# A change to a kernel

A Trainium2 kernel in Tile. Each change is traced through the code before it is run; then its result is given, and at the end why.

## The inputs

From the reference program:

~~~python
D_MODEL = 2048
BATCH = 1
SEQ = 256
DEPTH = 1
DEC_BATCH = 8
DEC_SEQ = 4
PAST_LEN = 2048
PAGE_SIZE = 128
EXPAND = 2
D_MIX = EXPAND * D_MODEL
D_RET = D_MIX // 2
D_RWKV = D_MIX - D_RET
RET_HEADS = 8
RET_HEAD_DIM = D_RET // RET_HEADS
RWKV_HEAD_DIM = 64
RWKV_HEADS = D_RWKV // RWKV_HEAD_DIM
DECAY_LORA = max(32, int(round(1.8 * math.sqrt(D_RWKV) / 32)) * 32)
A_LORA = DECAY_LORA
RET_CHUNK = 128
ROPE_THETA = 10000.0
NORM_EPS = 1e-6
GN_EPS = 1e-5
RWKV_GN_EPS = 64e-5
RET_Q = 0
RET_K = RET_Q + D_RET
RET_V = RET_K + D_RET
RET_G = RET_V + D_RET
RW_R = RET_G + D_RET
RW_K = RW_R + D_RWKV
RW_V = RW_K + D_RWKV
RW_G = RW_V + D_RWKV
RW_WD = RW_G + D_RWKV
RW_AD = RW_WD + DECAY_LORA
N_IN = RW_AD + A_LORA
N_SHIFT = 3 * D_RWKV + DECAY_LORA + A_LORA
kernel_name = 'hymba_retention_rwkv7_adaln_step'
_first_inputs = setup_inputs
_narrow_inputs = setup_inputs
~~~

The reference program's inputs, by name, type and shape:

~~~text
x_prompt: float32 [1, 256, 2048]
x_sample: float32 [8, 4, 2048]
c_prompt: float32 [1, 2048]
c_sample: float32 [8, 2048]
state_ret: float32 [1, 8, 8, 256, 256]
state_rwkv: float32 [1, 8, 32, 64, 64]
state_shift: float32 [1, 8, 2048]
norm_w: float32 [1, 2048]
w_ada: float32 [1, 2048, 6144]
b_ada: float32 [1, 6144]
w_in: float32 [1, 2048, 16576]
mu_shift: float32 [1, 6336]
w0_decay: float32 [1, 2048]
w2_decay: float32 [1, 96, 2048]
a0: float32 [1, 2048]
a2: float32 [1, 96, 2048]
k_k: float32 [1, 2048]
k_a: float32 [1, 2048]
r_k: float32 [1, 32, 64]
ln_x_w: float32 [1, 2048]
ln_x_b: float32 [1, 2048]
w_out: float32 [1, 4096, 2048]
final_norm_w: float32 [2048]
~~~

## The kernel

This version passes the check below. Parts that the changes do not touch are left out, as marked.

~~~python
import math
from contextlib import ExitStack
import numpy as np
import concourse.bass as bass
import concourse.tile as tile
from concourse import mybir
from concourse._compat import with_exitstack
F32 = mybir.dt.float32
F32R = mybir.dt.float32r
AF = mybir.ActivationFunctionType
ALU = mybir.AluOpType
AX = mybir.AxisListType
PSUM = bass.MemoryType.PSUM
P = 128
D = 2048
KT = D // P
TP = 256
NB = 8
TS = 4
NS = NB * TS
NR = TP + NS
C_PREV = 0
C_PR = NB
C_SM = NB + TP
NH = NB + NR
RH = 8
WH = 32
LORA = 96
C_SHIFT = (8192, 10240, 12288)
C_RWG = 14336
C_LORA = 16384
CH = 32
HB = CH // 2
NC = TP // CH
LAMBDA = math.exp(-0.5)
def _consts():
# ... lines 37 to 39 left out
    def add(name, a):
        a = np.asarray(a, np.float32)
        full = np.zeros((P, int(np.prod(a.shape[1:]))), np.float32)
        full[: a.shape[0]] = a.reshape(a.shape[0], -1)
        parts.append((name, full))
    inv = (10000.0 ** (-np.arange(P) / P)).astype(np.float32)
    pos = np.concatenate([np.arange(TP), np.tile(2048 + np.arange(TS), NB)]).astype(np.float32)
# ... lines 47 to 52 left out
    same = (s // TS) == (t // TS)
# ... lines 54 to 67 left out
    live = (p % 32) < 8
# ... lines 69 to 85 left out
CONSTS, CW = _consts()
CFIRST = CW["cos"][0]
GAM = [1.0 - 2.0 ** (-5.0 - h) for h in range(RH)]
# ... lines 89 to 96 left out
):
# ... lines 98 to 100 left out
    MUL, ADD, SUB = ALU.mult, ALU.add, ALU.subtract
    ctx.enter_context(tc.manual_schedule())
    cp = ctx.enter_context(tc.tile_pool(name="cp", bufs=1))
    wp = ctx.enter_context(tc.tile_pool(name="wp", bufs=1))
    pacc = ctx.enter_context(tc.tile_pool(name="pacc", bufs=3, space=PSUM))
    ptp = ctx.enter_context(tc.tile_pool(name="ptp", bufs=3, space=PSUM))
    pch = ctx.enter_context(tc.tile_pool(name="pch", bufs=2, space=PSUM))
    yp = ctx.enter_context(tc.tile_pool(name="yp", bufs=1))
    mx = ctx.enter_context(tc.tile_pool(name="mx", bufs=1))
    rw_ctx = ctx.enter_context(ExitStack())
    rwp = rw_ctx.enter_context(tc.tile_pool(name="rw", bufs=1))
    hp_ctx = ctx.enter_context(ExitStack())
    hp_ = hp_ctx.enter_context(tc.tile_pool(name="hp", bufs=1, side="right"))
    def tps(name):
        return ptp.tile([P, 512], F32, tag="tp", name=name)
    def mm(out, lhsT, rhs, start=True, stop=True):
        T.matmul(out, lhsT, rhs, start=start, stop=stop)
    def mm4(out, lhsT, rhs):
        four[0] = True
        T.matmul(out, lhsT, rhs, start=True, stop=True)
        four[0] = False
    def tt(eng, out, in0, in1, op):
        eng.tensor_tensor(out=out, in0=in0, in1=in1, op=op)
    def stt(out, in0, scalar, in1, op0, op1):
        V.scalar_tensor_tensor(out=out, in0=in0, scalar=scalar, in1=in1, op0=op0, op1=op1)
    def ts(eng, out, in0, s1, s2, op0, op1=None):
        if op1 is None:
            eng.tensor_scalar(out=out, in0=in0, scalar1=s1, scalar2=None, op0=op0)
        else:
            eng.tensor_scalar(out=out, in0=in0, scalar1=s1, scalar2=s2, op0=op0, op1=op1)
    def act(out, in_, func, scale=1.0, bias=0.0):
        S.activation(out=out, in_=in_, func=func, bias=bias, scale=scale)
    c9 = lambda t: t.rearrange("p (c t) -> p c t", t=CH)
    bb = lambda t: t.rearrange("p (b t) -> p b t", t=TS)
    r128 = lambda ap: ap.rearrange("a (n f) -> (a n) f", f=P)
    quad = lambda h, i: slice(64 * h + 32 * i, 64 * h + 32 * i + 32)
    hs2 = [slice(0, 64), slice(64, 128)]
    ha2 = [slice(0, 32), slice(64, 96)]
    cst0 = cp.tile([P, CFIRST], F32, name="cst0")
    cst1 = cp.tile([P, CONSTS.shape[1] - CFIRST], F32, name="cst1")
    def K(name):
        o, n = CW[name]
        return cst0[:, o:o + n] if o < CFIRST else cst1[:, o - CFIRST:o - CFIRST + n]
    idn = K("ident")
    y = yp.tile([P, 32, NR], F32, name="y")
    yf = y.rearrange("p a b -> p (a b)")
    pt1 = cp.tile([P, P], F32, name="pt1")
    pt2 = cp.tile([P, 96], F32, name="pt2")
    der = cp.tile([P, 48 + 64], F32, name="der")
    modG = cp.tile([P, KT, 9], F32, name="modG")
    modS = rwp.tile([P, 32, 9], F32, tag="on", name="modS")
    cT = cp.tile([P, 9 * KT + 32], F32, name="cT")
    nhalf = cp.tile([P, 18], F32, name="nhalf")
    mul = cp.tile([LORA, 4], F32, name="mul")
    twd = cp.tile([LORA, NR], F32, name="twd")
    tad = cp.tile([LORA, NR], F32, name="tad")
    HS = rwp.tile([P, KT, 9], F32, tag="itmp", name="HS")
    Hhi = hp_.tile([P, KT, NH], F32R, name="Hhi")
    Hlo = hp_.tile([P, KT, NH], F32R, name="Hlo")
    class Ctx:
        def __init__(self):
            self.done, self.urgent, self.dep = {}, False, 0.0
        def ready(self):
            return max(self.done.values(), default=0.0)
    clk = {"PE": 0.0, "DVE": 0.0, "ACT": 0.0, "POOL": 0.0, "DMA": 0.0}
    cur = [Ctx()]
    LAT = 0.2
    SAME = 0.12
    def account(eng, cost):
        c = cur[0]
        t = max([clk[eng], clk["PE"]] + [v if e != eng else v - LAT + c.dep for e, v in c.done.items() if eng != "PE"])
        clk[eng] = t + cost
        if eng == "PE":
            recent.append((t, cost * weight[0]))
        c.done[eng] = t + cost + LAT
    def free(ap):
        n = 1
        for d in ap.shape[1:]:
            n *= d
        return n
# ... lines 181 to 195 left out
    def c_dve(name, a, k):
        if name == "scalar_tensor_tensor" and not isinstance(k["scalar"], float):
            return (free(k["out"]) / 0.96 + 128) * 1e-3
        return (free(k["in_"] if name == "tensor_reduce" else a[1] if name == "bn_stats" else (k["out"] if "out" in k else a[0])) / 0.96 + 62) * 1e-3
    def c_act(name, a, k):
        return (free(k["out"] if "out" in k else a[0]) * 0.94 + 100) * 1e-3
    def c_pool(name, a, k):
        n = free(k["out"] if "out" in k else a[0])
        if k.get("op") == ALU.pow:
            pow_end[0] = max(clk["POOL"], cur[0].ready()) + n * 0.182
        return (n * (182 if k.get("op", k.get("op0")) == ALU.pow else 2.2) + 70) * 1e-3
    class Eng:
        def __init__(self, name, e, cost):
            self.name, self.e, self.cost = name, e, cost
        def __getattr__(self, n):
            f = getattr(self.e, n)
            def g(*a, **k):
                account(self.name, self.cost(n, a, k))
                return f(*a, **k)
            return g
    V, S = Eng("DVE", nc.vector, c_dve), Eng("ACT", nc.scalar, c_act)
    G, T = Eng("POOL", nc.gpsimd, c_pool), Eng("PE", nc.tensor, c_pe)
    active, flags = [], {}
    pow_end = [0.0]
    IY = 1
    SP = 99
    SPC = 1.2
    BM = 0.8
    PM = 1.5
    def pool_free():
        return max(clk["POOL"], pow_end[0] + PM)
    LIM = {"DVE": 2, "ACT": 2}
    EARLY = 0.4
    SOON = 1.5
    def spawn(gen, delay=0):
        active.append([gen, Ctx(), clk["PE"] + 0.7 * delay, None, None])
    THR = 0
    WIN = 3.4
    recent = []
    def load_of_pe():
        since = clk["PE"] - WIN
        while recent and recent[0][0] < since:
            recent.pop(0)
        return sum(c for _, c in recent) / WIN
    PART, CHAIN = "part", "chain"
    HOLD = 0.8
    def tick(all_=False, parted=False):
        held = []
# ... lines 244 to 260 left out
    def step(item):
        old, cur[0] = cur[0], item[1]
        item[4] = None
        try:
            item[3] = next(item[0])
        except StopIteration:
            active.remove(item)
        cur[0] = old
    def flag(name):
        flags[name] = cur[0].ready()
    def wait(*names):
        while not all(n in flags for n in names):
            yield
        cur[0].done["flag"] = max(flags[n] for n in names)
        yield
    def pace(us=0.7):
        cur[0].done["DMA"] = clk["PE"] + us
        yield
    def dma(us):
        clk["DMA"] = max(clk["DMA"], clk["PE"]) + us
        return clk["DMA"] + 2.2
    def drain(*names):
        n0 = 0
        while not all(n in flags for n in names):
            tick(True)
            clk["PE"] += 0.2
            n0 += 1
            assert n0 < 20000, (names, [(i[0].__name__, i[0].gi_frame.f_lineno) for i in active], sorted(map(str, flags)))
    RAW, SPL, AHEAD, GR = 6, 4, 3, 3
    blocks = []
    PB = 0.3
    VC = 1.0
    HOL = 0
    SLK = 1
    ADA_TAGS = ("b4", "vkt", "s0b", "s0b", "AR", "BKt", "SC", "BK", "UV", "XR")
    class Block:
        def __init__(self, src, slots, after=None, before=None, is_split=True, width=512):
            self.src, self.slots, self.after = src, slots, ({} if after is None else after)
            self.before, self.is_split, self.width = before, is_split, width
            self.raw = self.hi = self.lo = None
            self.step, self.free, self.ticks, self.tag, self.at = 0, 1e9, 1, None, (0, 2)
        def load(self):
            if self.tag is None:
                self.raw = wp.tile([P, 512], F32, tag="raw", name="raw", bufs=RAW)
            else:
                self.raw = mx.tile([P, 1024], F32, tag=self.tag, name="raw", bufs=ADA_TAGS.count(self.tag))
            k = self.src.shape[0] // P
            load(out=self.raw[:, :self.width].rearrange("p (k c) -> p k c", k=k),
                 in_=self.src.rearrange("(k p) c -> p k c", p=P))
            self.there = dma(self.width * 1.43e-3)
        def prep(self, step, slack=False):
# ... lines 312 to 316 left out
            if step == 0:
                self.hi = wp.tile([P, 512], F32R, tag="hi", name="whi", bufs=SPL)
                S.copy(self.hi[:, a], self.raw[:, a])
            else:
                self.lo = wp.tile([P, 512], F32R, tag="lo", name="wlo", bufs=SPL)
# ... lines 322 to 325 left out
    def wblocks(src, ncol, kgroups, widths, rhs, n, evacs, before=None, spare=None, kc=2, merge=True):
# ... lines 327 to 329 left out
        for ki, k0 in enumerate(kgroups):
# ... lines 331 to 342 left out
            def slot(part, ki=ki):
                for b, k, j, k2, kind in part:
                    w, o = widths[j], sum(widths[:j])
                    first = k == kgroups[0] and kind == 0
                    if first:
                        pool, tag = {"ch": (pch, "ch"), "tp": (ptp, "tp")}.get(spare[j] if spare else "", (pacc, "acc"))
                        accs[j] = pool.tile([P, 512], F32, tag=tag, name="acc2" if spare else "acc")
                    a = slice(k2 * ncol + o, k2 * ncol + o + w)
                    rh, rl = rhs(k)
                    mm(accs[j][:w, :n], (b.lo if kind == 2 else b.hi)[:, a], rl if kind == 1 else rh,
                       start=first, stop=(ki == last and k2 == kc - 1 and kind == 2))
# ... lines 354 to 362 left out
    def feed(n):
        while loaded[0] < n:
            b = blocks[loaded[0]]
            q, lim = ring.setdefault(b.tag, []), RAW if b.tag is None else ADA_TAGS.count(b.tag)
            if len(q) >= lim and q[-lim].free > clk["PE"] + HOL:
                break
            q.append(b)
            b.load()
            loaded[0] += 1
# ... lines 372 to 408 left out
    def ada_blocks(n):
# ... lines 410 to 412 left out
        for kb in range(nb):
# ... lines 414 to 418 left out
            def slot(kb=kb, blk=blk):
                k0 = per * kb
                if k0 == 0 or per == 2 and kb % 2 == 0:
                    box["ps"] = tps("adaps")
# ... lines 423 to 429 left out
                if kb == (1 if per == 2 else nb - 1):
# ... lines 431 to 433 left out
                    box["sb"] = mx.tile([P, 256], F32, tag="adasb", name="adasb")
# ... lines 435 to 460 left out
    c9h = [mx.tile([9, 1024], F32, tag=t, name="c9") for t in ("AR", "BKt")]
# ... lines 462 to 468 left out
    pr1 = mx.tile([P, P], F32, tag="kf", name="pr1")
    pr2 = mx.tile([96, P], F32, tag="khi", name="pr2")
# ... lines 471 to 490 left out
    for i in range(2):
        th = mx.tile([9, 1024], F32, tag="SC", name="th")
        act(th, c9h[i], AF.Tanh, scale=0.5)
        stt(c9h[i], th, 1.0, c9h[i], ADD, MUL)
    ps = tps("cps")
# ... lines 496 to 498 left out
    ps = tps("pps")
# ... lines 500 to 503 left out
    st = cp.tile([P, 4], F32, name="st")
    st2 = cp.tile([P, 4], F32, name="st2")
    G.memset(st, 1.0)
    G.memset(st2, 1.0)
    for i, a in enumerate((xt[0], xt[1], xs)):
        n = a.shape[0]
        for hh, acc in enumerate((st, st2)):
            junk = mx.tile([P, 1024], F32, tag="BK" if hh else "UV", name="junk")
# ... lines 512 to 517 left out
    ps = tps("pps2")
# ... lines 519 to 524 left out
    def hnorm(k):
        f = slice(k * P, (k + 1) * P)
        ps = tps("hps")
# ... lines 528 to 531 left out
        hf = rwp.tile([P, NH], F32, tag="wc", name="hf", bufs=2)
# ... lines 533 to 541 left out
    def h_gen(k):
        yield from wait(("ada", k // 2), ("ada", 8 + k // 2))
        hnorm(k)
        yield
        flag(("h", k))
    def mixed(acc, dst, w, mu, omu):
        act(dst[:w], acc[:w, C_PR:NH], AF.Identity, scale=omu)
        stt(dst[:w, 1:TP], acc[:w, C_PR:C_SM - 1], mu, dst[:w, 1:TP], MUL, ADD)
        dv, sv = bb(dst[:w, TP:NR]), bb(acc[:w, C_SM:NH])
        stt(dv[:, :, 1:TS], sv[:, :, 0:TS - 1], mu, dv[:, :, 1:TS], MUL, ADD)
        stt(dv[:, :, 0], acc[:w, 0:NB], mu, dv[:, :, 0], MUL, ADD)
    def w_tile(name, tag="wc"):
        return rwp.tile([P, NH], F32, tag=tag, name=name, bufs=2)[:, 0:NR]
    def silu2(dst, ps):
        t = w_tile("sgt")
        act(t, ps, AF.Tanh, scale=0.5)
        act(dst, ps, AF.Copy, scale=0.5)
        stt(dst, t, 1.0, dst, ADD, MUL)
    shift_rhs = lambda k: (Hhi[:, k, :], Hlo[:, k, :])
    plain_rhs = lambda k: (Hhi[:, k, C_PR:NH], Hlo[:, k, C_PR:NH])
    KG = tuple(range(0, KT, 2))
    def in_group(c0, shift, evacs, before=None, ncol=256, widths=(P, P), spare=None, merge=True):
        return wblocks(w_in[0, :, c0:c0 + ncol], ncol, KG, widths, shift_rhs if shift else plain_rhs,
                       NH if shift else NR, evacs, before, spare, merge=merge)
    def lora_evac(j, acc):
        dst = (twd, tad)[j]
        mixed(acc, dst, LORA, mul[:, j:j + 1], mul[:, 2 + j:3 + j])
        if j == 0:
            act(twd, twd, AF.Tanh)
        else:
            flag("lora")
    eps_ = []
    for i in range(2):
        ep = rwp.tile([P, NC, 33], F32, name=f"ep{i}")
        es = rwp.tile([P, NB, 5], F32, name=f"es{i}")
# ... lines 577 to 579 left out
    keep = rwp.tile([P, NR], F32, name="keep")
# ... lines 581 to 583 left out
    def shift_gen():
        for g in range(4):
            ps = tps("shp")
            for i in range(4):
                T.transpose(ps[0:9, i * P:(i + 1) * P], HS[:, 4 * g + i, :], idn)
            so = mx.tile([9, 512], F32, tag="b4", name="sho")
            S.copy(so, ps[0:9, :])
            yield
            store(out=shift_p[0, :, g * 512:(g + 1) * 512], in_=so[0:1, :])
            store(out=shift_s[0, :, g * 512:(g + 1) * 512], in_=so[1:9, :])
            yield
    def rwkv_blocks(q):
        f0 = 256 * q
        PT = [2 * q, 2 * q + 1]
        B = {"q": q}
# ... lines 599 to 604 left out
        def before():
            if q > 0:
                drain(("bk", q - 1))
            B["w2"] = w2 = rwp.tile([LORA, 2, 256], F32, tag="w2", name="w2")
            load(out=w2[:, 0, :], in_=w2_decay[0, :, f0:f0 + 256])
            load(out=w2[:, 1, :], in_=a2[0, :, f0:f0 + 256])
            B["w2t"] = clk["PE"] + 6.0
            B["em"] = rwp.tile([P, 2, NR], F32, tag="em", name="em")
            B["ta"] = rwp.tile([P, 2, NR], F32, tag="ta", name="ta")
            B["dec"] = [rwp.tile([P, 16], F32, tag=f"dec{p}", name="dec", bufs=2) for p in range(2)]
            spawn(lora_gen(), 4)
            spawn(main_gen())
        def load_state():
            spawn(state_gen())
        def state_gen():
            if q > 0:
                yield from wait(("out", q - 1, 0), ("out", q - 1, 1))
            B["s0r"] = []
            for p in range(2):
                s0r = rwp.tile([P, NB, 2, 32], F32, tag=f"s0r{p}", name="s0r")
# ... lines 625 to 636 left out
        def evac(what):
            def f(j, acc):
                if what == "g":
                    silu2(sg[:, j, :], acc[:, :NR])
                else:
                    i = "rkv".index(what)
                    if what != "r" and j == 0:
                        if q > 0:
                            drain(("bps", q - 1))
                        B[what + "w"] = rwp.tile([P, 2, NR], F32, tag=what + "w", name=what + "w")
# ... lines 647 to 652 left out
        def lora_gen():
            w2, em, ta = B["w2"], B["em"], B["ta"]
            cur[0].done["DMA"] = B["w2t"]
            yield
            yield from wait("lora")
            if q > 0:
                yield from wait(("bps", q - 1))
            t1s = []
            for p in range(2):
# ... lines 662 to 684 left out
        def main_gen():
            em, ta = B["em"], B["ta"]
            cur[0].urgent = q == 7
            yield from wait(("k", q))
            kw = B["kw"]
            yield
# ... lines 691 to 693 left out
            for p in range(2):
                sq = w_tile("sq", "wa")
                act(sq, kw[:, p], AF.Square, scale=kkc(p))
                sqs.append(sq)
            yield
# ... lines 699 to 702 left out
            yield
            yield from wait(("la", q))
            if q > 1:
                yield from wait(("ops", q - 2))
            ar = mx.tile([P, 2, 9, 2, CH], F32, tag="BK" if q % 2 else "AR", name="AR")
            AR = [ar[:, p] for p in range(2)]
            for p in range(2):
                ep, es = eps_[p]
                stt(AR[p][:, 0:8, 0, :], c9(kkn[p][:, 0:TP]), -1.0, ep[:, :, 0:32], MUL, MUL)
                stt(bb(AR[p][:, 8, 0, :]), bb(kkn[p][:, TP:NR]), -1.0, es[:, :, 0:4], MUL, MUL)
                yield
            kps = []
            for p in range(2):
                kp = w_tile("kp", "wb")
                act(kp, ta[:, p], AF.Identity, scale=kah(p), bias=kaq(p))
                stt(ta[:, p], ta[:, p], 1.0, kkn[p], ADD, MUL)
                kps.append(kp)
                yield
                tt(V, kp, kp, kw[:, p], MUL)
            yield from wait(("r", q))
            for p in range(2):
                ep, es = eps_[p]
                tt(V, AR[p][:, 0:8, 1, :], c9(r[:, p, 0:TP]), ep[:, :, 1:33], MUL)
                tt(V, bb(AR[p][:, 8, 1, :]), bb(r[:, p, TP:NR]), es[:, :, 1:5], MUL)
                yield
            if q < 7:
                BK = [y[:, o:o + 2, :].rearrange("p a b -> p (a b)").rearrange("p (c a t) -> p c a t", a=2, t=CH)
                      for o in (14, 30)]
            else:
                yield from wait(("ops", q - 1))
                bk = mx.tile([P, 2, 9, 2, CH], F32, tag="AR", name="BK")
                BK = [bk[:, p] for p in range(2)]
            for p in range(2):
                stt(BK[p][:, :, 0, :], c9(ta[:, p]), 0.5, c9(em[:, p]), MUL, MUL)
                tt(V, BK[p][:, :, 1, :], c9(kps[p]), c9(em[:, p]), MUL)
                yield
                stt(kps[p], r[:, p], rkc(p), kps[p], MUL, MUL)
            flag(("bk", q))
            if 0 < q < 7:
                yield from wait(("ops", q - 1))
            BKt = mx.tile([P, 2, 9, 64], F32, tag="BKt", name="BKt")
            SC = mx.tile([P, 2, 9, 64], F32, tag="SC", name="SC")
            UV = mx.tile([P, 2, 9, 64], F32, tag="UV", name="UV")
            B.update(AR=AR, BKt=BKt, SC=SC, UV=UV)
# ... lines 747 to 749 left out
            scps, sc8 = [pch.tile([P, 512], F32, tag="ch", name="scp") for p in range(2)], [tps("scp") for p in range(2)]
            for c in range(9):
                for p in range(2):
                    for h in range(2):
                        o = hs2[h ^ p]
                        t = scps[p][o, 64 * c:64 * c + 64] if c < 8 else sc8[p][o, 0:64]
                        mm4(t, flat(BK[p][hs2[h], c]), flat(AR[p][hs2[h], c]))
            for p in range(2):
                tt(V, SC[:, p, 0:8, :], scps[p].rearrange("p (c t) -> p c t", t=64),
                   mk[:, 0:64].unsqueeze(1).to_broadcast([P, 8, 64]), MUL)
                tt(V, SC[:, p, 8, :], sc8[p][:, 0:64], mk[:, 64:128], MUL)
            yield from pace(SPC)
            B["zt"] = mx.tile([P, 1056], F32, tag="b4", name="zt")
            spawn(inv_gen(), 1)
            spawn(turn_gen(BK, BKt))
            yield from wait(("v", q))
            spawn(bonus_gen(kps))
            vw = B["vw"]
            yield from wait(("turn", q))
            V.transpose(UV[:, 0, :, 32:64], c9(vw[:, 0, :]))
            yield
            for h in range(2):
                S.copy(UV[quad(h, 1), 0, :, 0:32], UV[quad(h, 0), 0, :, 32:64])
            yield
            tq = rwp.tile([P, NR], F32, tag="tq", name="tq")
            V.transpose(tq, vw[:, 1])
            yield
            for h in range(2):
                for i in range(2):
                    S.copy(UV[quad(1 - h, 1), 1, :, 32 * i:32 * i + 32], c9(tq)[quad(h, i)])
                yield
            if q > 0:
                yield from wait(("xr", q - 1))
            XR = mx.tile([P, 2, 9, 64], F32, tag="XR", name="XR")
            B["XR"] = XR
            yield PART
            avps, av8 = [pch.tile([P, 512], F32, tag="ch", name="avp") for p in range(2)], tps("avp")
            for p in range(2):
                for c in range(9):
                    for h in hs2:
                        v = slice(h.start + 32, h.stop)
                        t = avps[p][h, 64 * c:64 * c + 64] if c < 8 else av8[h, 64 * p:64 * p + 64]
                        mm(t, SC[v, p, c, :], UV[v, p, c, :])
            for p in range(2):
                act(XR[:, p, 0:8, :].rearrange("p c k -> p (c k)"), avps[p], AF.Copy, scale=K("amask"))
            act(XR[:, :, 8, :], av8[:, 0:128].rearrange("p (a k) -> p a k", a=2), AF.Copy, scale=K("amask"))
            yield from pace(SPC)
            yield from wait(("inv", q), ("bkt", q))
            spawn(sample_gen(), 2)
            yield from chain_gen()
            cur[0].urgent = q == 7
            yield from wait(("smp", q), ("bps", q))
            yield from out_gen()
        def head_sum(src, dst, norm=False):
            hsum = rwp.tile([P, 2, 9], F32, tag="hsum", name="hsum")
            hsh = rwp.tile([P, 2, 9], F32, tag="hsh", name="hsh")
            for p in range(2):
                tq = rwp.tile([P, NR], F32, tag="tq", name="tq")
                V.transpose(tq, src[p])
                V.tensor_reduce(out=hsum[:, p], in_=c9(tq), axis=AX.X, op=ADD)
            for b in range(4):
                V.tensor_copy(hsh[32 * b:32 * b + 32], hsum[32 * (b ^ 1):32 * (b ^ 1) + 32])
            tt(V, hsum, hsum, hsh, ADD)
            if norm:
                ts(V, hsum, hsum, 1e-24, None, ALU.max)
                yield
                tt(G, hsum, hsum, nhalf[:, 0:18].rearrange("p (a c) -> p a c", a=2), ALU.pow)
            yield
            for p in range(2):
                V.transpose(dst(p), hsum[:, p].unsqueeze(2).to_broadcast([P, 9, CH]))
        def bonus_gen(kps):
            vw = B["vw"]
            yield from head_sum(kps, lambda p: yd(p))
            for p in range(2):
                tt(V, yd(p), yd(p), vw[:, p], MUL)
                yield
            flag(("bps", q))
        def turn_gen(BK, BKt):
            T2 = B["UV"][:, 1]
            for a in range(2):
                s = slice(32 * a, 32 * a + 32)
                V.transpose(T2[:, :, s], BK[1][:, :, a, :])
                V.transpose(BKt[:, 0, :, s], BK[0][:, :, a, :])
                yield
            for h in range(2):
                for i in range(2):
                    for a in range(2):
                        S.copy(BKt[quad(1 - h, a), 1, :, 32 * i:32 * i + 32], T2[quad(h, i), :, 32 * a:32 * a + 32])
                    yield
            flag(("turn", q))
            for h in range(2):
                low, high = BKt[quad(h, 0), 0, :, 32:64], BKt[quad(h, 1), 0, :, 0:32]
                sw = c9(B["zt"][96:128, 0:288])
                S.copy(sw, low)
                S.copy(low, high)
                S.copy(high, sw)
                yield
            flag(("bkt", q))
        def inv_gen():
            SC = B["SC"]
# ... lines 850 to 858 left out
            itmp = rwp.tile([P, 256], F32, tag="itmp", name="itmp")
# ... lines 860 to 869 left out
            for j in range(1, HB - 1):
                n = HB - 1 - j
                shape = [32, 2, n, j]
                tv = itmp[32:64, :2 * n * j].rearrange("b (a i s) -> b a i s", a=2, s=j)
                tt(V, tv, diag[:, :, j + 1:, j:j + 1].to_broadcast(shape), diag[:, :, j:j + 1, 0:j].to_broadcast(shape), MUL)
                tt(V, diag[:, :, j + 1:, 0:j], diag[:, :, j + 1:, 0:j], tv, ADD)
                if j % IY == 0:
                    yield
            cur[0].dep = 0.0
            V.transpose(xr_.rearrange("t s b -> t (s b)"), x3[:, :, 0:HB].rearrange("b t s -> b s t"))
            V.transpose(xt_.rearrange("s t b -> s (t b)"), xbf)
            B["WT"] = WT = rwp.tile([P, 2, NC, CH], F32, tag="WT", name="WT")
            MR = rwp.tile([P, 2 * NC, HB], F32, tag="MR", name="MR")
            wv = WT.rearrange("s p c t -> s (p c) t")
            yield
            for h in range(2):
                S.copy(MR[ha2[h]], xr_[:, :, 16 * h:16 * h + 16].rearrange("t s b -> t b s"))
            for h in range(2):
                S.copy(wv[ha2[h]], xt_[:, :, 16 * h:16 * h + 16].rearrange("s t b -> s b t"))
            yield PART
            ps = tps("iva")
            for i in range(2 * NC):
                for a in ha2:
                    mm(ps[a, HB * i:HB * i + HB], SC[a, i // NC, i % NC, 0:CH], MR[a, i, :])
            S.copy(itmp[0:32], ps[0:32, 0:256])
            V.tensor_copy(itmp[64:96], ps[64:96, 0:256])
            yield PART
            ps = tps("ivb")
            for i in range(2 * NC):
                for a in ha2:
                    mm(ps[a.start:a.start + HB, HB * i:HB * i + HB], itmp[a, HB * i:HB * i + HB], wv[a, i, HB:])
            for a in ha2:
                a = slice(a.start, a.start + HB)
                V.tensor_copy(wv[a, :, HB:], ps[a, 0:256].rearrange("s (i t) -> s i t", t=HB))
            yield
            flag(("inv", q))
        def chain_gen():
            AR, BKt, UV, XR, WT, dec = B["AR"], B["BKt"], B["UV"], B["XR"], B["WT"], B["dec"]
            St, SP = [None, None], [None, None]
            cur[0].urgent = False
            chs = [pch.tile([P, 512], F32, tag="ch", name="ch") for p in range(2)]
            yield PART
            for c in range(NC):
                if c > 0:
                    for p in range(2):
                        for h in range(2):
                            mm4(chs[p][hs2[h ^ p], 0:64], AR[p][hs2[h], c].rearrange("p a t -> p (a t)"), St[p][hs2[h], :])
                    for p in range(2):
                        tt(V, XR[:, p, c, :], chs[p][:, 0:64], XR[:, p, c, :], ADD)
                    yield CHAIN
                for p in range(2):
                    for a in ha2:
                        mm4(chs[p][a.start + 32 * p:a.stop + 32 * p, 64:128], WT[a, p, c, :], XR[a, p, c, :])
                for p in range(2):
                    S.copy(UV[0:32, p, c, :], chs[p][32 * p:32 * p + 32, 64:128])
                    V.tensor_copy(UV[64:96, p, c, :], chs[p][64 + 32 * p:96 + 32 * p, 64:128])
                yield CHAIN
                for p in range(2):
                    for h in range(2):
                        mm4(chs[p][hs2[h ^ p], 128:192], BKt[hs2[h], p, c, :], UV[hs2[h], p, c, :])
                for p in range(2):
                    sn = rwp.tile([P, 64], F32, tag=f"S{p}", name=f"S{p}", bufs=2)
                    d = dec[p][:, c:c + 1]
                    if c == 0:
                        ts(V, sn, chs[p][:, 128:192], d, None, MUL)
                    else:
                        stt(sn, chs[p][:, 128:192], d, SP[p], MUL, ADD)
                    St[p] = sn
                    if c < NC - 1:
                        sp = rwp.tile([P, 64], F32, tag=f"SP{p}", name=f"SP{p}")
                        ts(V, sp, sn, dec[p][:, c + 1:c + 2], None, MUL)
                        SP[p] = sp
                yield CHAIN
            sos = []
            for p in range(2):
                so = rwp.tile([P, 64], F32, tag=f"SP{p}", name="so")
                V.transpose(so, St[p])
                sos.append(so)
            spawn(so_gen(sos), 3)
            cur[0].urgent = False
        def so_gen(sos):
            for p in range(2):
                for h in range(2):
                    for kh in range(2):
                        store(out=rwkv_p[0, 0, 2 * PT[p] + h, :, 32 * kh:32 * kh + 32].rearrange(
                                  "(vh vl) k -> vl vh k", vl=32),
                              in_=sos[p][64 * h + 32 * kh:64 * h + 32 * kh + 32, :].rearrange(
                                  "p (vh k) -> p vh k", k=32))
                        yield from pace()
        def state_out(p, s0r):
            for h in range(2):
                for kh in range(2):
                    for vh in range(2):
                        store(out=rwkv_s[0, :, 2 * PT[p] + h, 32 * vh:32 * vh + 32,
                                         32 * kh:32 * kh + 32].rearrange("b v k -> v b k"),
                              in_=s0r[64 * h + 32 * kh:64 * h + 32 * kh + 32, :, vh, :])
                        dma(0.19)
                        yield from pace()
            flag(("out", q, p))
        def sample_gen():
            AR, BKt, SC, UV, XR, dec = B["AR"], B["BKt"], B["SC"], B["UV"], B["XR"], B["dec"]
            yield from wait(("s0r", q), ("bkt", q))
            bm = K("bmask").unsqueeze(2).to_broadcast([P, NB, 64])
            fl = lambda t: t.rearrange("p b v -> p (b v)")
            ob = lambda t: t.rearrange("p (b v) -> p b v", b=NB)
            s0s = mx.tile([P, 2, NB, 64], F32, tag="b4", name="s0")
            xs_ = rwp.tile([P, 2, 64], F32, tag="MR", name="xs")
# ... lines 977 to 1003 left out
            for p in range(2):
                tt(G, uvm[p], UV[:, p, 8, :].unsqueeze(1).to_broadcast([P, NB, 64]), bm, MUL)
                tt(V, s0s[:, p], s0s[:, p], dcs[p], MUL)
                yield
            yield PART
            sps = [tps("sps") for p in range(2)]
            for p in range(2):
                for h in range(2):
                    mm4(sps[p][hs2[h ^ p]], BKt[hs2[h], p, 8, :], fl(uvm[p])[hs2[h]])
            for p in range(2):
                tt(V, uvm[p], ob(sps[p]), dcs[p], MUL)
# ... lines 1015 to 1022 left out
        def out_gen():
            SC, UV, XR = B["SC"], B["UV"], B["XR"]
            bst = rwp.tile([P, 18, 6], F32, tag="bst", name="bst")
            gst = rwp.tile([P, 3, 18], F32, tag="gst", name="gst")
            yield PART
            ops, op8 = [pch.tile([P, 512], F32, tag="ch", name="ops") for p in range(2)], tps("ops")
            for p in range(2):
                for c in range(9):
                    for h in hs2:
                        t = ops[p][h, 64 * c:64 * c + 64] if c < 8 else op8[h, 64 * p:64 * p + 64]
                        mm(t, SC[h, p, c, :], UV[h, p, c, :])
            for p in range(2):
                xv = XR[:, p, 0:8, :].rearrange("p c k -> p (c k)")
                tt(V, xv, ops[p], xv, ADD)
            tt(V, XR[:, :, 8, :], op8[:, 0:128].rearrange("p (a k) -> p a k", a=2), XR[:, :, 8, :], ADD)
            yield from pace(SPC)
            flag(("ops", q))
            for p in range(2):
                for c in range(9):
                    V.bn_stats(bst[:, 9 * p + c], XR[:, p, c, :])
                yield
            mean, dif, var = gst[:, 0], gst[:, 1], gst[:, 2]
            tt(V, mean, bst[:, :, 1], bst[:, :, 4], ADD)
            tt(V, dif, bst[:, :, 1], bst[:, :, 4], SUB)
            tt(V, var, bst[:, :, 2], bst[:, :, 5], ADD)
            tt(V, dif, dif, dif, MUL)
            stt(var, dif, 16.0, var, MUL, ADD)
            ts(V, mean, mean, 0.5, None, MUL)
            yield
            ts(G, var, var, 1.0 / 64, 64e-5, MUL, ADD)
            tt(G, var, var, nhalf[:, 0:18], ALU.pow)
            yield
            for p in range(2):
                tt(V, XR[:, p], XR[:, p], gst[:, 0, 9 * p:9 * p + 9].unsqueeze(2).to_broadcast([P, 9, 64]), SUB)
                yield
            for p in range(2):
                o = XR[:, p]
                tt(V, o, o, gst[:, 2, 9 * p:9 * p + 9].unsqueeze(2).to_broadcast([P, 9, 64]), MUL)
                on = rwp.tile([P, NR], F32, tag="on", name="on")
                yield
                for h in range(2):
                    S.copy(o[quad(h, 0), :, 32 - 32 * p:64 - 32 * p], o[quad(h ^ p, 1), :, 0:32])
                yield
                if p == 1:
                    for h in range(2):
                        S.copy(o[quad(h, 1), :, 0:32], o[quad(1 - h, 1), :, 32:64])
                    yield
                V.transpose(c9(on), o[:, :, 32 - 32 * p:64 - 32 * p])
                yield
                if p == 1:
                    flag(("xr", q))
                stt(on, on, lnw(p), yd(p), MUL, ADD)
                stt(yd(p), on, lnb(p), sg[:, p], ADD, MUL)
                yield
            flag(("rw", q))
# ... lines 1078 to 1082 left out
    def rtile(shape, tag, bufs=1, dt=F32):
        return mx.tile(shape, dt, tag=tag, name=tag, bufs=bufs)
# ... lines 1085 to 1088 left out
    def ret_blocks(h):
        f0 = 256 * h
        B = {}
# ... lines 1092 to 1108 left out
        def vev(j, acc):
            if j == 0:
                after_prev("reto")
                B["v"] = rtile([P, 2, NR], "vT")
            S.copy(B["v"][:, j], acc[:, :NR])
            if j == 1:
                flag(("rv", h))
        def gev(j, acc):
            if j == 0:
                after_prev("ret")
                B["g"] = rtile([P, 2, NR], "sgr")
            silu2(B["g"][:, j], acc[:, :NR])
            if j == 1:
                flag(("rg", h))
        def before():
            spawn(mix())
        def after_prev(what):
            if h > 0:
                drain((what, h - 1))
        def mix():
            dj, kdc, eps = K("dj"), K("kd"), K("eps")
            djs, kds, hl = K("djs"), K("kds"), K("hl")
            if h > 0:
                yield from wait(("ret", h - 1))
            S0, there = {}, {}
            def load_s0(i):
                r, x = divmod(i, 2)
                S0[i] = rtile([P, 2, 2, 256], "s0b", 2)
                for gi in range(2):
                    load(out=S0[i][:, gi], in_=state_ret[0, 4 * x + 2 * gi + r, h].rearrange("(dt d) e -> d dt e", d=P))
                there[i] = dma(1.46)
            def next_s0(g, t):
                cur[0].done["DMA"] = t
                yield
                load_s0(g)
            load_s0(0)
            load_s0(1)
            yield from wait(("rv", h))
            q, k, vT = B[0], B[1], B["v"]
            cur[0].urgent = False
# ... lines 1149 to 1152 left out
            def rep(t, dt):
                return t[:, dt, TP:NR].rearrange("p (b t) -> p b t", t=4).unsqueeze(2).to_broadcast([P, NB, 4, 4])
# ... lines 1155 to 1198 left out
            def norm1(*ii):
                for i in ii:
                    V.bn_stats(stats[:, i], on[i])
                    V.bn_aggr(mv[:, i], stats[:, i])
                yield
                a, n = slice(ii[0], ii[-1] + 1), len(ii)
                tt(G, rs[:, a, 0], mv[:, a, 1], eps[:, 3 * h + ii[0]:3 * h + ii[0] + n], ADD)
                tt(G, rs[:, a, 0], rs[:, a, 0], nhalf[:, 0:n], ALU.pow)
                for i in ii:
                    ts(G, rs[:, i, 1:2], mv[:, i, 0:1], rs[:, i, 0:1], -1.0, MUL, MUL)
            def norm2(i):
                act(on[i], on[i], AF.Identity, scale=rs[:, i, 0:1], bias=rs[:, i, 1:2])
# ... lines 1211 to 1284 left out
            yield
            yield from wait(("rg", h), ("rw", h))
            sg = B["g"]
            for et in range(2):
# ... lines 1289 to 1315 left out
    NT = 24
    gate = [b for n in range(16, NT) for b in ada_blocks(n)]
    def with_gate(unit, every=10):
        for i, b in enumerate(unit):
            blocks.append(b)
            if gate and i % every == 0:
                blocks.extend((gate.pop(0), gate.pop(0)))
# ... lines 1323 to 1325 left out
    O = {}
    def split_pair(i, pool=False):
        k0 = korder[i]
        hi, lo = O[i]
        S.copy(hi, y[:, k0:k0 + 2])
        yield
        tt(G if pool else V, lo, y[:, k0:k0 + 2], hi.bitcast(F32), SUB)
        yield
        flag(("ys", k0))
    def first_split():
        yield from wait(("bkt", 7))
        pair = mx.tile([P, 2, 2, NR], F32R, tag="AR", name="ypair")
        O[0] = (pair[:, 0], pair[:, 1])
        yield from split_pair(0)
    late_g = []
    CUT = 24
# ... lines 1342 to 1350 left out
    def out_pool(first, n):
        p2 = ctx.enter_context(tc.tile_pool(name=f"p2{first}", bufs=1, side="right" if first == 1 else "left",
                                            reuse_waits="tile"))
        for i in range(first, first + n):
            O[i] = tuple(p2.tile([P, 2, NR], F32R, name=f"y{part}{i}") for part in ("hi", "lo"))
    def out_before():
        hp_ctx.close()
        out_pool(1, 8)
        spawn(split_gen())
        tick()
    def split_gen():
        cur[0].urgent = True
        for i in range(1, 16):
            if i == 9:
                yield from wait(("rw", 7))
                rw_ctx.close()
                out_pool(9, 7)
            if korder[i] == 14:
                yield from wait(("ret", 7))
            yield from split_pair(i, i % SP == SP - 1)
        load(out=xv[0], in_=x_prompt[0, 0:P, :])
# ... lines 1372 to 1375 left out
    xv = [yf[:, 0:D], yf[:, D:2 * D], yf[0:NS, 2 * D:3 * D]]
    fw = yf[:, 3 * D:4 * D]
    sst = mx.tile([P, 3, KT], F32, tag="adasb", name="sst")
    G.memset(sst, 0.0)
    def out_evac(o0):
        def f(j, acc):
            o = o0 + j
            drain(("ada", 16 + o // 2))
            if o >= 4:
                drain(("o", o - 4))
            yt = mx.tile([P, NR], F32, tag=("rot0", "rot1", "UV", "BKt")[o % 4], name="yt")
            act(yt[:, 0:TP], acc[:, 0:TP], AF.Copy, scale=modG[:, o, 0:1])
            tt(V, bb(yt[:, TP:NR]), bb(acc[:, TP:NR]),
               modG[:, o, 1:9].unsqueeze(2).to_broadcast([P, NB, TS]), MUL)
            spawn(out_gen2(o, yt), 3)
        return f
    def out_gen2(o, yt):
        f = slice(o * P, (o + 1) * P)
        yield from wait("xv")
        ps = tps("otp")
        T.transpose(ps[:, 0:P], yt[:, 0:P], idn)
        T.transpose(ps[:, P:2 * P], yt[:, P:2 * P], idn)
        T.transpose(ps[0:NS, 2 * P:3 * P], yt[:, TP:NR], idn)
        jk = mx.tile([P, 3, P], F32, tag="vT" if o % 2 else "sgr", name="jk")
# ... lines 1400 to 1410 left out
    def out_group(o0, n, kg, kc, before=None, spare=None):
        return wblocks(w_out[0, :, o0 * P:(o0 + n) * P], n * P, kg, (P,) * n, y_rhs, NR, out_evac(o0), before, spare, kc=kc)
# ... lines 1413 to 1415 left out
        b.before = (lambda old=old, k0=k0: (old() if old else None, drain(("ys", k0))))
# ... lines 1417 to 1431 left out
    rr = mx.tile([P, 3], F32, name="rr")
    V.tensor_reduce(out=rr, in_=sst, op=ALU.add, axis=AX.X)
# ... lines 1434 to 1444 left out
_INS = ['x_prompt', 'x_sample', 'c_prompt', 'c_sample', 'state_ret', 'state_rwkv', 'state_shift',
        'norm_w', 'w_ada', 'b_ada', 'w_in', 'mu_shift', 'w0_decay', 'w2_decay', 'a0', 'a2', 'k_k',
        'k_a', 'r_k', 'ln_x_w', 'ln_x_b', 'w_out', 'final_norm_w']
_OUTS = [((1, 256, 2048), 'float32'), ((8, 4, 2048), 'float32'), ((1, 1, 8, 256, 256), 'float32'),
         ((1, 1, 32, 64, 64), 'float32'), ((1, 1, 2048), 'float32'), ((1, 8, 8, 256, 256), 'float32'),
         ((1, 8, 32, 64, 64), 'float32'), ((1, 8, 2048), 'float32')]
def kernel(**inputs):
# ... lines 1452 to 1456 left out
    for name, a in named:
        arrays[f"in_{name}_dram"] = a
        args.append(nc.dram_tensor(f"in_{name}_dram", a.shape, mybir.dt.from_np(a.dtype), kind="ExternalInput").ap())
    for i, (shape, dtype) in enumerate(_OUTS):
        dt = mybir.dt.from_np(np.dtype(dtype))
        args.append(nc.dram_tensor(f"out_{i}_dram", shape, dt, kind="ExternalOutput").ap())
# ... lines 1463 to 1467 left out
~~~

## The check

Each version is built for the chip and then run in the instruction-level simulator with its race detector on. The run must end, and the outputs must be finite and agree with the reference within bounds. A version can fail by a data race, a semaphore race, a deadlock, NaN or inf, wrong values, a read of memory that it has not written, or a refusal by the build. The simulator fills memory that was never written with NaN and refuses most reads of bytes that still belong to an earlier tile. Tile gives a tile its slot at its first write; tiles of one tag take their slots in the order in which the code first writes them, while other ready work may be reordered; a deadlock over slots is found when the kernel is built.

## Change 1, to the kernel above

~~~diff
--- before.py
+++ after.py
@@ -703,9 +703,10 @@
             yield
             yield from wait(("la", q))
             if q > 1:
-                yield from wait(("ops", q - 2))
+                yield from wait(("xr", q - 2))
             ar = mx.tile([P, 2, 9, 2, CH], F32, tag="BK" if q % 2 else "AR", name="AR")
             AR = [ar[:, p] for p in range(2)]
+            B["O"] = ar.rearrange("p a c x t -> p a (c x t)")[:, :, 0:320].rearrange("p a (j k) -> p a j k", j=5)
             for p in range(2):
                 ep, es = eps_[p]
                 stt(AR[p][:, 0:8, 0, :], c9(kkn[p][:, 0:TP]), -1.0, ep[:, :, 0:32], MUL, MUL)
@@ -783,15 +784,20 @@
             XR = mx.tile([P, 2, 9, 64], F32, tag="XR", name="XR")
             B["XR"] = XR
             yield PART
-            avps, av8 = [pch.tile([P, 512], F32, tag="ch", name="avp") for p in range(2)], tps("avp")
-            for p in range(2):
-                for c in range(9):
-                    for h in hs2:
-                        v = slice(h.start + 32, h.stop)
-                        t = avps[p][h, 64 * c:64 * c + 64] if c < 8 else av8[h, 64 * p:64 * p + 64]
-                        mm(t, SC[v, p, c, :], UV[v, p, c, :])
-            for p in range(2):
-                act(XR[:, p, 0:8, :].rearrange("p c k -> p (c k)"), avps[p], AF.Copy, scale=K("amask"))
+            avp, av8 = pch.tile([P, 512], F32, tag="ch", name="avp"), tps("avp")
+            av5 = avp.rearrange("p (a j k) -> p a j k", a=2, j=4)
+            xr5 = XR[:, :, 0:8, :].rearrange("p a (j b) k -> p a j b k", b=2)
+            for p in range(2):
+                for c in range(8):
+                    for x in range(2):
+                        mm4(av5[quad(x, c % 2), p, c // 2], SC[quad(x, 1), p, c, 0:CH], UV[quad(x, 1), p, c, :])
+            for p in range(2):
+                for x in range(2):
+                    mm(av8[hs2[x], 64 * p:64 * p + 64], SC[quad(x, 1), p, 8, :], UV[quad(x, 1), p, 8, :])
+            for b in (1, 0):
+                act(xr5[:, :, :, b], av5, AF.Copy, scale=K("amask"))
+            for x in range(2):
+                S.copy(xr5[quad(x, 0), :, :, 1], av5[quad(x, 1)])
             act(XR[:, :, 8, :], av8[:, 0:128].rearrange("p (a k) -> p a k", a=2), AF.Copy, scale=K("amask"))
             yield from pace(SPC)
             yield from wait(("inv", q), ("bkt", q))
@@ -888,19 +894,28 @@
                 S.copy(wv[ha2[h]], xt_[:, :, 16 * h:16 * h + 16].rearrange("s t b -> s b t"))
             yield PART
             ps = tps("iva")
-            for i in range(2 * NC):
-                for a in ha2:
-                    mm(ps[a, HB * i:HB * i + HB], SC[a, i // NC, i % NC, 0:CH], MR[a, i, :])
-            S.copy(itmp[0:32], ps[0:32, 0:256])
-            V.tensor_copy(itmp[64:96], ps[64:96, 0:256])
+            for c in range(NC):
+                for p in range(2):
+                    i = NC * p + c
+                    for a in ha2:
+                        mm4(ps[a.start + 32 * p:a.stop + 32 * p, HB * i:HB * i + HB], SC[a, p, c, 0:CH], MR[a, i, :])
+            for p in range(2):
+                s = slice(128 * p, 128 * p + 128)
+                S.copy(itmp[0:32, s], ps[32 * p:32 * p + 32, s])
+                V.tensor_copy(itmp[64:96, s], ps[64 + 32 * p:96 + 32 * p, s])
             yield PART
             ps = tps("ivb")
-            for i in range(2 * NC):
-                for a in ha2:
-                    mm(ps[a.start:a.start + HB, HB * i:HB * i + HB], itmp[a, HB * i:HB * i + HB], wv[a, i, HB:])
+            for c in range(NC):
+                for p in range(2):
+                    i = NC * p + c
+                    for a in ha2:
+                        mm4(ps[a.start + 32 * p:a.start + 32 * p + HB, HB * i:HB * i + HB], itmp[a, HB * i:HB * i + HB],
+                            wv[a, i, HB:])
             for a in ha2:
-                a = slice(a.start, a.start + HB)
-                V.tensor_copy(wv[a, :, HB:], ps[a, 0:256].rearrange("s (i t) -> s i t", t=HB))
+                for p in range(2):
+                    o = a.start + 32 * p
+                    V.tensor_copy(wv[a.start:a.start + HB, NC * p:NC * p + NC, HB:],
+                                  ps[o:o + HB, 128 * p:128 * p + 128].rearrange("s (i t) -> s i t", t=HB))
             yield
             flag(("inv", q))
         def chain_gen():
@@ -1021,25 +1036,27 @@
                 spawn(state_out(p, B["s0r"][p]))
             flag(("smp", q))
         def out_gen():
-            SC, UV, XR = B["SC"], B["UV"], B["XR"]
-            bst = rwp.tile([P, 18, 6], F32, tag="bst", name="bst")
-            gst = rwp.tile([P, 3, 18], F32, tag="gst", name="gst")
+            SC, UV, XR, O = B["SC"], B["UV"], B["XR"], B["O"]
+            bst = rwp.tile([P, 10, 6], F32, tag="bst", name="bst")
+            gst = rwp.tile([P, 3, 10], F32, tag="gst", name="gst")
             yield PART
-            ops, op8 = [pch.tile([P, 512], F32, tag="ch", name="ops") for p in range(2)], tps("ops")
+            ops, op8 = pch.tile([P, 512], F32, tag="ch", name="ops"), tps("ops")
+            op5 = ops.rearrange("p (a j k) -> p a j k", a=2, j=4)
+            xr5 = XR[:, :, 0:8, :].rearrange("p a (j b) k -> p a j b k", b=2)
             for p in range(2):
                 for c in range(9):
-                    for h in hs2:
-                        t = ops[p][h, 64 * c:64 * c + 64] if c < 8 else op8[h, 64 * p:64 * p + 64]
-                        mm(t, SC[h, p, c, :], UV[h, p, c, :])
-            for p in range(2):
-                xv = XR[:, p, 0:8, :].rearrange("p c k -> p (c k)")
-                tt(V, xv, ops[p], xv, ADD)
-            tt(V, XR[:, :, 8, :], op8[:, 0:128].rearrange("p (a k) -> p a k", a=2), XR[:, :, 8, :], ADD)
+                    for x in range(2):
+                        t = op5[quad(x, 1 - c % 2), p, c // 2] if c < 8 else op8[quad(x, 1), 64 * p:64 * p + 64]
+                        mm4(t, SC[hs2[x], p, c, CH:], UV[hs2[x], p, c, :])
+            tt(V, O[:, :, 0:4], op5, xr5[:, :, :, 0], ADD)
+            for x in range(2):
+                tt(V, O[quad(x, 0), :, 0:4], op5[quad(x, 0)], xr5[quad(x, 1), :, :, 1], ADD)
+                tt(V, O[quad(x, 1), :, 4], op8[quad(x, 1), 0:128].rearrange("p (a k) -> p a k", a=2), XR[quad(x, 1), :, 8], ADD)
             yield from pace(SPC)
             flag(("ops", q))
             for p in range(2):
-                for c in range(9):
-                    V.bn_stats(bst[:, 9 * p + c], XR[:, p, c, :])
+                for j in range(5):
+                    V.bn_stats(bst[:, 5 * p + j], O[:, p, j])
                 yield
             mean, dif, var = gst[:, 0], gst[:, 1], gst[:, 2]
             tt(V, mean, bst[:, :, 1], bst[:, :, 4], ADD)
@@ -1050,24 +1067,21 @@
             ts(V, mean, mean, 0.5, None, MUL)
             yield
             ts(G, var, var, 1.0 / 64, 64e-5, MUL, ADD)
-            tt(G, var, var, nhalf[:, 0:18], ALU.pow)
-            yield
-            for p in range(2):
-                tt(V, XR[:, p], XR[:, p], gst[:, 0, 9 * p:9 * p + 9].unsqueeze(2).to_broadcast([P, 9, 64]), SUB)
-                yield
-            for p in range(2):
-                o = XR[:, p]
-                tt(V, o, o, gst[:, 2, 9 * p:9 * p + 9].unsqueeze(2).to_broadcast([P, 9, 64]), MUL)
+            tt(G, var, var, nhalf[:, 0:10], ALU.pow)
+            yield
+            for p in range(2):
+                tt(V, O[:, p], O[:, p], gst[:, 0, 5 * p:5 * p + 5].unsqueeze(2).to_broadcast([P, 5, 64]), SUB)
+                yield
+            for p in range(2):
+                tt(V, O[:, p], O[:, p], gst[:, 2, 5 * p:5 * p + 5].unsqueeze(2).to_broadcast([P, 5, 64]), MUL)
                 on = rwp.tile([P, NR], F32, tag="on", name="on")
                 yield
                 for h in range(2):
-                    S.copy(o[quad(h, 0), :, 32 - 32 * p:64 - 32 * p], o[quad(h ^ p, 1), :, 0:32])
-                yield
-                if p == 1:
-                    for h in range(2):
-                        S.copy(o[quad(h, 1), :, 0:32], o[quad(1 - h, 1), :, 32:64])
+                    for i in range(2):
+                        for b in range(2):
+                            S.copy(XR[quad(h, i), p, b::2, 0:32], O[quad(h ^ p, 1 - b), p, 0:5 - b, 32 * i:32 * i + 32])
                     yield
-                V.transpose(c9(on), o[:, :, 32 - 32 * p:64 - 32 * p])
+                V.transpose(c9(on), XR[:, p, :, 0:32])
                 yield
                 if p == 1:
                     flag(("xr", q))
~~~

### Trace

1. Hunks in order.
 - `main_gen` start: the wait changes from `("ops", q - 2)` to `("xr", q - 2)`. `B["O"]` becomes a view of `ar` (tag "BK" for odd q, "AR" for even q), 320 of the 576 floats of each p.
 - The `avp` block: two "ch" banks become one, with 32-column stationaries, outputs in `quad(x, c % 2)`, and new evacuation into XR.
 - `inv_gen`: the outputs of "iva" and "ivb" move to partition offset 32p, and the copies follow.
 - `out_gen`: one "ch" bank; results go to O; `bst` and `gst` shrink from 18 to 10.
 - Tail: normalisation runs on O, copies go O to XR, and the transpose reads XR.

2. First product, shapes. `av5` is [128, 2, 4, 64], which is 512 floats, one bank. For c=0 the output is quad(x,0), j=0; for c=5 it is quad(x,1), j=2; for c=7 it is quad(x,1), j=3. Every quadrant, p and j is written once, so the full-bank `act` reads no unwritten word.

3. Do two row tiles write one bank and quadrant here, which the Trainium skill's PSUM page reports as a collision? Quad(x, b) receives only products whose stationary lies in `quad(x, 1)`, so each quadrant has one row tile. In `av8`, half x likewise comes only from quad(x,1). Each matmul is its own group, so clearing the bits harms nothing.

4. Evacuation. For b=1, `act` writes odd XR chunks from `av5`: quad 0 receives even-chunk data, wrong for the moment. For b=0, even chunks receive quad 0 correctly. `S.copy(xr5[quad(x, 0), :, :, 1], av5[quad(x, 1)])` then replaces the wrong quad-0 values. That copy is unscaled, so it needs amask to be 1 in quad 0. In quad 1 amask must already be 0: the old `out_gen` added the full 64-row SC·UV product, V rows included, to XR, so a nonzero mask would have counted V twice. `_consts` is partly left out, so the value 1 in quad 0 cannot be read. A 0/1 mask is what its name and use suggest.

5. "iva": i = 8p + c. For p=0, c=0, a=0:32 the output is partitions 0:32, columns 0:16. For p=1, c=7, a=64:96 it is partitions 96:128, columns 240:256. The copies take `s` = 128p to 128p+128 from partitions 32p and 64+32p, exactly the written blocks. Row tile 0 feeds quadrants 0 and 1 only; row tile 64 feeds 2 and 3.

6. "ivb": M = 16 at a.start+32p. The copy reads `ps[o:o + HB, 128 * p:128 * p + 128]` into `wv[..., 8p:8p+8, HB:]`. All 16 partitions and 128 columns were written, so indices agree.

7. `out_gen` products. K = 64 from `hs2[x]`, M = 32 into `quad(x, 1 - c % 2)`: even c in quad 1, odd c in quad 0. `O[:, :, 0:4] = op5 + xr5[..., 0]` is right in quad 1. Quad 0 is then redone with `xr5[quad(x, 1), :, :, 1]`, the R part of odd chunks. Is that add legal with inputs in different quadrants? One input is PSUM and one is SBUF; the rule on the VectorE page concerns two SBUF inputs, and at most one PSUM input is used.

8. Slot j=4 of O in quad(x,0) is not written by `out_gen` before `bn_stats` reads it. Are those bytes NaN? They are `AR[p][:, 4]`, written in `main_gen` through the same tile (both halves, by the `stt` and the `tt`), so they are finite. The result there is never used: for b=1 the copy takes `0:5 - b`, four slots, from quad 0.

9. Tail mapping. The destination `XR[quad(h, i), p, b::2, 0:32]` has 5 chunks for b=0 (0,2,4,6,8) and 4 for b=1, matching `0:5 - b`. For p=0 quad(h,i) gets half i of head rows `quad(h, ·)`; for p=1 those of 1-h, as the old copies gave. All four quadrants of all nine chunks are written before `V.transpose`.

10. O over AR in time. AR is read by `chain_gen` and, for chunk 8, by `sample_gen`. `out_gen` runs after `chain_gen` and after `wait(("smp", q), ("bps", q))`, so overwriting is later in code, and dependencies on one tile are Tile's.

11. Lifetime of the slot. The last access to `ar` used to be before `flag(("ops", q))`. Now `bn_stats`, SUB, MUL and the `S.copy` reads of O come after that flag, up to `flag(("xr", q))`. For a normal q the next tile of the same tag is `ar` of q+2, now held by `wait(("xr", q - 2))`. That closes that user.

12. Other users of tag "AR" and "BK". `first_split` takes "AR" after `("bkt", 7)`, behind the last reads of BK 7. But at q=7 there is `yield from wait(("ops", q - 1))` followed by `bk = mx.tile([P, 2, 9, 2, CH], F32, tag="AR", name="BK")`. The tile of q=6 has the tag "AR", bufs=1, and holds O of q=6. This wait was not changed.

13. Does another line put xr 6 before that write? Earlier waits of `main_gen` at q=7 are `("k", 7)`, `("la", 7)`, `("xr", 5)`, `("r", 7)` and `("ops", 6)`. `wait(("xr", q - 1))` comes only before the XR tile, later. `before()` drains `("bk", 6)`, and kw drains `("bps", 6)`; neither implies xr 6. No printed line closes it.

14. Run of it. If `main_gen` 7 is parked at `("ops", 6)`, it resumes within a few ticks of the flag. `out_gen` 6 still has two yields of `bn_stats`, the pow on POOL, two SUB yields, and the p loop before xr 6. So `stt(BK[0]...)` on VectorE is issued ahead of `bn_stats` or later VectorE work on O of q=6. The slot is freed only after those accesses, and VectorE runs its queue in order, so the write waits for instructions behind it: a slot deadlock.

15. Is it parked there? The order of units and `tick` are left out. AR alternates two tags, and for 0 < q < 7 the wait on `("ops", q - 1)` is placed after `flag(("bk", q))`. Both make sense if main q reaches BK before ops q-1. If r 7 instead arrives after xr 6, nothing goes wrong.

16. Remaining: "ch" demand falls from two tiles to one in two places, and `nhalf[:, 0:10]` lies within 18. Both close.

17. Weighing: the arithmetic and layout hold. The one open place is bk at q=7 taking the "AR" slot on the old flag, while O of q=6 is still to be read. It depends on the emitted order, which evidence tilts towards overlap. The forecast is a deadlock over that slot at build, with a pass if `out_gen` 6 is already finished.

Verdict before the run: it deadlocks (chance of passing: 42 in 100).

### Result

The version deadlocked.

~~~text
DeadlockException: Deadlock detected!
Tile BK_16858 (needed by I-16859, InstTensorScalarPtr from kernel.py::214) is waiting for a slot of tag 'AR' of pool 'mx' (bufs=1); all of that tag's slots are held by AR_14695.
Tile raw_17033 (needed by I-17034, InstDMACopy from kernel.py::308) is waiting for a slot of tag 'raw' (without tag= or offset=, a tile's tag is its name) of pool 'wp' (bufs=6); all of that tag's slots are held by raw_16750, raw_16836, raw_16871, raw_16903, raw_16934, raw_16969.
If the tiles on a line above must be live at the same time, raise bufs= for their tag or give some of them another tag.
  line 1477, in kernel: with tile.TileContext(nc) as tc:
~~~

## Trying a fix

Steps 12 to 14 found this fault: BK_16858 is `bk` of q = 7, and AR_14695, holding tag 'AR' (bufs=1), is `ar` of q = 6, still read through O. The raw_17033 line likely follows from it. The write must wait for `("xr", q - 1)`.

~~~diff
--- before.py
+++ after.py
@@ -731,5 +731,5 @@
                       for o in (14, 30)]
             else:
-                yield from wait(("ops", q - 1))
+                yield from wait(("xr", q - 1))
                 bk = mx.tile([P, 2, 9, 2, CH], F32, tag="AR", name="BK")
                 BK = [bk[:, p] for p in range(2)]
~~~

Every read of O of q = 6 is emitted before `flag(("xr", q))`, so the first write of `bk` comes behind them. That flag also follows `ops` of q = 6, which keeps BKt, SC and UV ordered, and `out_gen` of q = 6 needs nothing from q = 7. What remains is a left-out user of the tags or an `amask` that is not 1 in quad 0; both look unlikely. Chance of passing: 86 in 100.

The patched version passed the check.

The run confirms that `wait(("xr", q - 1))` before `bk` clears the deadlock; the amask value and each hunk alone stay unproven, and the patched version was not run on a chip. The patch cures the fault. It gives up the overlap of `main_gen` 7, from the first write of `bk` on, with the part of `out_gen` 6 up to its flag `xr`; the part of `main_gen` 7 before that wait may still overlap it. "The write must wait for" is too strong: a flag after the last copy out of `O`, ahead of `V.transpose(c9(on), ...)`, would also cover the reads.

## Why change 1 failed

The rule, from the check's text and the message: a slot is granted at the first write and comes free only after the old tile's last access, so that access must not itself have to wait for the new first write, whether behind it in an engine's queue or through a dependency. Before the change, the last access to `ar` came ahead of `flag(("ops", q))`, and the wait on `("ops", q - 1)` before `bk` covered it.

On a chip. The build stops while the instructions are being ordered, so no program exists and nothing reaches a chip.

The trace in hindsight. Steps 12 to 14 decided it, and they hold.

Step 15 rested on the left-out `tick` and unit order; the result settles it: q = 7 did reach `BK` before `out_gen` of q = 6 had finished. Step 4's amask value of 1 rested on the left-out `_consts`, and step 10's reads of AR by `sample_gen` on left-out lines. The patched version still has the unscaled copy and the mask, so its pass supports step 4. It also keeps `O` in `ar` for every q, so its pass supports the layout of steps 7 to 10. No second fault was named.

To carry over. When a change keeps a single-slot tile in use past the flag that its successor waits on, check every tile that takes the same tag, the special-case trip (here q = 7) included, and see that a wait ahead of its first write, or the order of the code, puts that write behind the new last access.
